# A change to a kernel

A Trainium2 kernel in Tile for eight cores. Each change is traced through the code before it is run; then its result is given, and at the end why.

## The inputs

From the reference program:

~~~python
D_MODEL = 1024
BATCH = 1
SEQ = 512
DEPTH = 1
D_CONV = 512
CONV_GROUPS = 8
CONV_WIDTH = 3
HG_HEADS = 4
HG_KD = 128
HG_VD = 128
D_HG = HG_HEADS * HG_KD
D_MIX = D_CONV + D_HG
D_IN = 3 * D_CONV + 4 * D_HG
CHUNK = 32
PEER_HEADS = 8
N_KEYS = 128
N_EXPERTS = N_KEYS * N_KEYS
D_QUERY = 256
HALF_Q = D_QUERY // 2
PEER_TOPK = 16
TOKEN_BLOCK = 128
EPS = 1e-6
kernel_name = "hymba_conv_hgrn2_peer_block"
_drawn_inputs = setup_float32
def setup_float32(seed: int = 0) -> dict:
    key = jax.random.key(0)
    ks = jax.random.split(key, 16)
    f32 = jnp.float32
    nrm = lambda k, shp: jax.random.normal(k, shp, f32)
    return {
        "x": nrm(ks[0], (BATCH, SEQ, D_MODEL)),
        "norm_mix": 1.0 + 0.02 * nrm(ks[1], (DEPTH, D_MODEL)),
        "w_in": nrm(ks[2], (DEPTH, D_MODEL, D_IN)) * D_MODEL ** -0.5,
        "conv_w": nrm(ks[3], (DEPTH, CONV_WIDTH, D_CONV)) * CONV_WIDTH ** -0.5,
        "conv_gain": 1.0 + 0.02 * nrm(ks[4], (DEPTH, D_CONV)),
        "hg_lb_logits": 0.1 * nrm(ks[5], (DEPTH + 1, D_HG)),
        "hg_gain": 1.0 + 0.02 * nrm(ks[6], (DEPTH, HG_VD)),
        "w_out": nrm(ks[7], (DEPTH, D_MIX, D_MODEL)) * D_MIX ** -0.5,
        "norm_ffn": 1.0 + 0.02 * nrm(ks[8], (DEPTH, D_MODEL)),
        "peer_wq": nrm(ks[9], (DEPTH, D_MODEL, PEER_HEADS * D_QUERY)) * D_MODEL ** -0.5,
        "peer_keys": nrm(ks[10], (DEPTH, PEER_HEADS, 2, N_KEYS, HALF_Q)) * HALF_Q ** -0.5,
        "peer_u": nrm(ks[11], (DEPTH, N_EXPERTS, D_MODEL)) * D_MODEL ** -0.5,
        "peer_v": nrm(ks[12], (DEPTH, N_EXPERTS, D_MODEL)) * PEER_HEADS ** -0.5,
        "norm_f": 1.0 + 0.02 * nrm(ks[13], (D_MODEL,)),
    }
def setup_float32(seed=0):
    import zlib
    import numpy as np
    out = dict(_drawn_inputs(seed))
    spreads = {}
    factors = {'conv_gain': 8.456,
     'hg_lb_logits': 5.408,
     'hg_gain': 12.493,
     'norm_ffn': 8.644,
     'norm_f': 7.547}
    for name, (base, spread) in spreads.items():
        noise = np.random.default_rng([zlib.crc32(name.encode()), seed]).standard_normal(out[name].shape)
        drawn = base * np.exp(spread * noise) if base else spread * noise
        out[name] = __import__('jax').numpy.asarray(drawn.astype(out[name].dtype))
    for name, factor in factors.items():
        out[name] = (out[name] * factor).astype(out[name].dtype)
    return out
def setup_inputs():
    return {k: jnp.asarray(v).astype(jnp.bfloat16) for k, v in setup_float32(0).items()}
~~~

## The kernel

This version passes the check below.

~~~python
import math
from contextlib import ExitStack
from concourse import mybir
import concourse.bass as bass
BF = mybir.dt.bfloat16
F32 = mybir.dt.float32
U32 = mybir.dt.uint32
U16 = mybir.dt.uint16
U8 = mybir.dt.uint8
AF = mybir.ActivationFunctionType
OP = mybir.AluOpType
EPS = 1e-6
G8 = [list(range(8))]
ALL = ("core_a", "core_b", "hbm")
def input_shard_spec():
    return {
        "conv_w": (None, None, ALL),
        "conv_gain": (None, ALL),
        "hg_lb_logits": (None, ("core_a", "core_b")),
        "hg_gain": (None, "hbm"),
        "peer_wq": (None, None, ALL),
        "peer_keys": (None, ALL, None, None, None),
        "peer_u": (None, ALL, None),
        "peer_v": (None, ALL, None),
    }
NB = 1
TB = 512 // NB
TO = 64 // NB
ND = 128 // TO
DW = 1024 // ND
NJ = DW // 128
NT = TB // 128
NC = TB // 32
GB = 4 // NB
CB = [(0, 1, 16), (1, 1, 8), (2, 2, 5), (4, 4, 3), (8, 8, 1)]
NCAND = sum(na * nb for _, na, nb in CB)
def kernel(tc, ins, outs):
    nc = tc.nc
    with ExitStack() as st:
        body(st, tc, nc, ins, outs)
def body(st, tc, nc, ins, outs):
    cst = st.enter_context(tc.sbuf_pool(name="cst", bufs=1))
    wk = st.enter_context(tc.sbuf_pool(name="wk", bufs=1))
    mstack = ExitStack()
    mp = mstack.enter_context(tc.sbuf_pool(name="mp", bufs=1))
    ps = st.enter_context(tc.psum_pool(name="ps", bufs=1))
    dr = st.enter_context(tc.tile_pool(name="dr", bufs=1, space=bass.MemoryType.DRAM))
    def bank(name, k, dt=F32):
        return ps.tile([128, 512 if dt == F32 else 1024], dt, name=name, tag=f"k{k}", bufs=1)
    def after(later, *earlier):
        for e in earlier:
            tc.add_manual_dep(later.ins, e.ins.name, mybir.DependencyInfo(mybir.DependencyClass.NoSync, mybir.DependencyReason.DATA), reason="order")
        return later
    class InOrder:
        def __init__(self, eng):
            self.eng, self.last = eng, None
        def __getattr__(self, name):
            fn = getattr(self.eng, name)
            def call(*a, **k):
                got = fn(*a, **k)
                if self.last is not None:
                    after(got, self.last)
                self.last = got
                return got
            return call
    ve, ac, pe = InOrder(nc.vector), InOrder(nc.scalar), InOrder(nc.tensor)
    prm = cst.tile([24, 128], BF, name="prm")
    ve.memset(prm[:], 0.0)
    ac.preload_act_table_set("sigmoid_and_others")
    def coll(o, i, op=None, stream=None, **kw):
        red = "reduce" in kw
        with tc.collective(replica_groups=G8, shared_outs=[o], shared_ins=[i] if red else [], sems=1, stream=stream) as cc:
            if red:
                kw["op"] = op
            inc = cc.remote_dma_broadcast_einops(o, i, remote_sem=cc.sems[0], **kw)
            cc.wait_inc(cc.sems[0], inc, acquire=[o], acquire_for_writing=[i] if red else [])
    x_in = ins["x"][0]
    xt = mp.tile([128, 4, 1024], BF, name="xt")
    for t in range(4):
        nc.sync.dma_start(out=xt[:, t], in_=x_in[t * 128:(t + 1) * 128, :])
    nc.sync.dma_start(out=prm[0:8, :], in_=ins["norm_mix"][0].rearrange("(a b) -> a b", b=128))
    nc.sync.dma_start(out=prm[8:16, :], in_=ins["norm_ffn"][0].rearrange("(a b) -> a b", b=128))
    pid = nc.sync.partition_id()
    hid = pid // 2
    wt = mp.tile([128, 8, 576], BF, name="wt")
    wr = ins["w_in"][0].rearrange("(k p) c -> p k c", p=128)
    for dst, off, n, idx in ((0, 2048, 128, hid), (256, 512, 64, pid), (320, 2560, 64, pid), (128, 1536, 128, hid),
                             (384, 0, 64, pid), (448, 3072, 64, pid), (512, 1024, 64, pid)):
        nc.sync.dma_start(out=wt[:, :, dst:dst + n], in_=wr[:, :, bass.ds(idx * n + off, n)])
    wq = mp.tile([128, 8, 256], BF, name="wq")
    nc.sync.dma_start(out=wq[:], in_=ins["peer_wq"][0].rearrange("(k p) c -> p k c", p=128))
    kys = mp.tile([128, 2, 128], BF, name="kys")
    nc.sync.dma_start(out=kys[:], in_=ins["peer_keys"][0, 0].rearrange("t n d -> n t d"))
    vs = wk.tile([128, 16, 1024], BF, name="vs")
    u_src = ins["peer_u"][0].rearrange("(i e) d -> e i d", e=128)
    v_src = ins["peer_v"][0].rearrange("(i e) d -> e i d", e=128)
    for c4 in range(2):
        nc.sync.dma_start(out=vs[:, c4 * 4:(c4 + 1) * 4], in_=u_src[:, c4 * 4:(c4 + 1) * 4])
    xown = mp.tile([128, DW], BF, name="xown")
    for d in range(ND):
        nc.sync.dma_start(out=xown[d * TO:(d + 1) * TO, :], in_=x_in[bass.ds(pid * TO, TO), d * DW:(d + 1) * DW])
    wo = mp.tile([128, 8, 1024], BF, name="wo")
    for hf in range(2):
        nc.sync.dma_start(out=wo[hf * 64:(hf + 1) * 64],
                          in_=ins["w_out"][0, hf * 512:(hf + 1) * 512].rearrange("(r p) d -> p r d", p=64))
    gf = cst.tile([64, 256], BF, name="gf")
    for h in range(2):
        nc.sync.dma_start(out=gf[h * 32:(h + 1) * 32], in_=ins["norm_f"].rearrange("(f h c) -> h f c", f=2, h=2)[h]
                          .unsqueeze(0).to_broadcast([16, 2, 256]))
    gp = InOrder(nc.gpsimd)
    idn = cst.tile([128, 128], BF, name="idn")
    gp.memset(idn[:], 0.0)
    gp.affine_select(idn[:], idn[:], pattern=[[-1, 128]], compare_op=OP.not_equal, fill=1.0, base=0, channel_multiplier=1)
    gp.dma_start(out=prm[20:22, :], in_=ins["hg_lb_logits"][:, :])
    gp.dma_start(out=prm[16:19, 0:64], in_=ins["conv_w"][0])
    gp.dma_start(out=prm[19:20, 0:64], in_=ins["conv_gain"][:, :])
    gp.dma_start(out=prm[22:23, 64:128], in_=ins["hg_gain"][:, :])
    mhalf = cst.tile([128, 4], F32, name="mhalf")
    gp.memset(mhalf[:], -0.5)
    qsc = cst.tile([128, 1], F32, name="qsc")
    gp.memset(qsc[:], -0.5 * math.log(128.0))
    epst = cst.tile([128, 1], F32, name="epst")
    gp.memset(epst[:], EPS)
    def late_constants():
        ones = cst.tile([128, 64], BF, name="ones")
        gp.memset(ones[:], 1.0)
        rmask = cst.tile([128, 16, 32], F32, name="rmask")
        gp.memset(rmask[:], 1.0)
        gp.memset(rmask[:, :, 0:1], 0.0)
        mask4 = cst.tile([128, 4], BF, name="mask4")
        gp.memset(mask4[:], 1.0)
        gp.affine_select(mask4[:], mask4[:], pattern=[[-32, 4]], compare_op=OP.is_ge, fill=0.0, base=0, channel_multiplier=1)
        gp.affine_select(mask4[:], mask4[:], pattern=[[32, 4]], compare_op=OP.is_ge, fill=0.0, base=31, channel_multiplier=-1)
        cmask = cst.tile([128, 128], BF, name="cmask")
        gp.memset(cmask[:], 1.0)
        gp.affine_select(cmask[:], cmask[:], pattern=[[1, 128]], compare_op=OP.is_ge, fill=0.0, base=0, channel_multiplier=-1)
        for j in range(1, 4):
            gp.affine_select(cmask[:, j * 32:(j + 1) * 32], cmask[:, j * 32:(j + 1) * 32], pattern=[[0, 32]],
                             compare_op=OP.is_ge, fill=0.0, base=-32 * j, channel_multiplier=1)
        pairm = cst.tile([128, ND, TO], F32, name="pairm")
        gp.memset(pairm[:], 0.0)
        for k in range(ND):
            gp.affine_select(pairm[:], pairm[:], pattern=[[0, ND], [-1, TO]], compare_op=OP.not_equal, fill=1.0,
                             base=-TO * k, channel_multiplier=1)
        pair8 = cst.tile([64, 2, 16, 2], F32, name="pair8")
        gp.memset(pair8[:], 0.0)
        for h in range(2):
            for f in range(2):
                gp.affine_select(pair8[:], pair8[:], pattern=[[0, 2], [-2, 16], [0, 2]], compare_op=OP.not_equal, fill=1.0,
                                 base=-32 * h - f, channel_multiplier=1)
        return ones, rmask, mask4, cmask, pairm, pair8
    ht = mp.tile([128, 8, TB], BF, name="ht")
    ss = mp.tile([128, NT], F32, name="ss")
    rs = mp.tile([128, NT], F32, name="rs")
    def sumsq(t, lo, hi, eng, acc):
        junk = mp.tile([128, 1024], BF, name="junk", bufs=2)
        if eng is ac:
            ac.activation(junk[:, lo:hi], xt[:, t, lo:hi], AF.Square, accum_out=acc)
        else:
            ve.scalar_tensor_tensor(junk[:, lo:hi], xt[:, t, lo:hi], 1.0, xt[:, t, lo:hi], op0=OP.mult, op1=OP.mult, accum_out=acc)
    sumsq(0, 0, 1024, ac, ss[:, 0:1])
    sumsq(1, 0, 1024, ve, ss[:, 1:2])
    ve.tensor_scalar(rs[:, 0:2], ss[:, 0:2], 1.0 / 1024, EPS, op0=OP.mult, op1=OP.add)
    gp.tensor_tensor(rs[:, 0:2], rs[:, 0:2], mhalf[:, 0:2], op=OP.pow)
    sumsq(2, 0, 1024, ac, ss[:, 2:3])
    sumsq(3, 0, 1024, ve, ss[:, 3:4])
    ac.activation(xt[:, 0], xt[:, 0], AF.Copy, scale=rs[:, 0:1])
    ve.tensor_scalar(xt[:, 1], xt[:, 1], rs[:, 1:2], None, op0=OP.mult)
    ve.tensor_scalar(rs[:, 2:4], ss[:, 2:4], 1.0 / 1024, EPS, op0=OP.mult, op1=OP.add)
    gp.tensor_tensor(rs[:, 2:4], rs[:, 2:4], mhalf[:, 0:2], op=OP.pow)
    tps = [bank("tp", k2, BF) for k2 in range(4)]
    def x_transposes(ts):
        for k2 in range(4):
            for kk in range(2):
                for t in ts:
                    o0 = kk * 512 + t * 128
                    k = k2 * 2 + kk
                    pe.transpose(tps[k2][:, o0:o0 + 128], xt[:, t, k * 128:(k + 1) * 128], idn[:])
    x_transposes((1,))
    x_transposes((0,))
    ve.tensor_scalar(xt[:, 2], xt[:, 2], rs[:, 2:3], None, op0=OP.mult)
    ve.tensor_scalar(xt[:, 3], xt[:, 3], rs[:, 3:4], None, op0=OP.mult)
    pp = bank("pp", 7, BF)
    pe.transpose(pp[:, 0:24], prm[:], idn[0:24, 0:24])
    prc = cst.tile([128, 24], F32, name="prc")
    ve.tensor_copy(prc[:], pp[:, 0:24])
    lbd = cst.tile([128, 3], F32, name="lbd")
    ve.tensor_sub(lbd[:, 1:2], prc[:, 20:21], prc[:, 21:22])
    ac.activation(lbd[:, 0:1], lbd[:, 1:2], AF.Sigmoid)
    x_transposes((2, 3))
    ones, rmask, mask4, cmask, pairm, pair8 = late_constants()
    dg = cst.tile([64, 3, 64], BF, name="dg")
    for j in range(3):
        gp.tensor_scalar(dg[:, j], idn[0:64, 0:64], prc[0:64, 16 + j:17 + j], None, op0=OP.mult)
    for k in (0, 2, 1, 3, 4, 6, 5, 7):
        src = tps[k // 2][:, k % 2 * 512:(k % 2 + 1) * 512]
        if k in (2, 3, 6):
            ac.activation(ht[:, k], src, AF.Copy, scale=prc[:, k:k + 1])
        else:
            ve.tensor_scalar(ht[:, k], src, prc[:, k:k + 1], None, op0=OP.mult)
    ve.tensor_scalar(lbd[:, 1:2], lbd[:, 0:1], -1.0, 1.0, op0=OP.mult, op1=OP.add)
    ve.tensor_scalar(lbd[:, 2:3], lbd[:, 0:1], -1.0, None, op0=OP.add)
    mh = wk.tile([128, 8, 256], BF, name="mh")
    wqT = mp.tile([128, 2, 8, 128], BF, name="wqT")
    kyT = mp.tile([128, 2, 128], BF, name="kyT")
    def evac(eng, out, in_):
        if eng is ac:
            ac.activation(out, in_, AF.Copy)
        else:
            ve.tensor_copy(out, in_)
    tqs = {}
    def wq_turn(p, k_):
        tqs[p] = bank("tq", k_, BF)
        for k in range(8):
            pe.transpose(tqs[p][:, k * 128:(k + 1) * 128], wq[:, k, p * 128:(p + 1) * 128], idn[:])
    def wq_keep(p, eng):
        evac(eng, wqT[:, p].rearrange("p a b -> p (a b)"), tqs[p][:])
    def prep_ky(k_, eng):
        tp = bank("tky", k_, BF)
        for p in range(2):
            pe.transpose(tp[:, p * 128:(p + 1) * 128], kys[:, p], idn[:])
        evac(eng, kyT[:].rearrange("p a b -> p (a b)"), tp[:, 0:256])
    pms = {}
    def mh_mul(k, k_):
        pm = pms[k] = bank("pm", k_)
        for kk in range(2):
            for p in range(2):
                o0 = kk * 256 + p * 128
                pe.matmul(pm[:, o0:o0 + 128], lhsT=wqT[:, p, k + kk], rhs=kyT[:, p], start=True, stop=True)
    def mh_keep(k, eng):
        evac(eng, mh[:, k:k + 2].rearrange("p a b -> p (a b)"), pms[k][:])
    ut = wk.tile([128, 16, 8, 128], BF, name="ut")
    hold = []
    tus = {}
    def u_turn(i, k_):
        tus[i] = bank("tu", k_, BF)
        for k in range(8):
            pe.transpose(tus[i][:, k * 128:(k + 1) * 128], vs[:, i, k * 128:(k + 1) * 128], idn[:])
    def u_keep(i, eng):
        evac(eng, ut[:, i].rearrange("p a b -> p (a b)"), tus[i][:])
    def proj_part(p, c0, m, k0, k1):
        for k in range(k0, k1):
            pe.matmul(p[0:m, 0:TB], lhsT=wt[:, k, c0:c0 + m], rhs=ht[:, k], start=(k == 0), stop=(k == 7))
    def proj(c0, m, name, tag):
        p = bank(name, tag)
        for k in range(8):
            pe.matmul(p[0:m, 0:TB], lhsT=wt[:, k, c0:c0 + m], rhs=ht[:, k], start=(k == 0), stop=(k == 7))
        return p
    pf = proj(0, 128, "pf", 4)
    sf = mp.tile([128, TB], F32, name="sf")
    ac.activation(sf[:], pf[:, 0:TB], AF.Sigmoid)
    ac.preload_act_table_set("natural_log_exp_and_others")
    kh = mp.tile([128, TB], F32, name="kh")
    ve.tensor_scalar(kh[:], sf[:], lbd[:, 2:3], lbd[:, 1:2], op0=OP.mult, op1=OP.add)
    lf = mp.tile([128, TB], F32, name="lf")
    ac.activation(lf[:], sf[:], AF.Ln, bias=lbd[:, 0:1], scale=lbd[:, 1:2])
    phv = proj(256, 128, "phv", 7)
    vT = mp.tile([128, TB], BF, name="vT")
    ve.tensor_copy(vT[:], phv[:, 0:TB])
    gc = mp.tile([128, TB], F32, name="gc")
    ve.tensor_tensor_scan(gc[:], rmask[:].rearrange("p a b -> p (a b)")[:, 0:TB], lf[:], 0.0, op0=OP.mult, op1=OP.add)
    pq = bank("pq", 5)
    proj_part(pq, 128, 128, 0, 4)
    tv = bank("tv", 0, BF)
    for t in range(NT):
        pe.transpose(tv[:, t * 64:(t + 1) * 64], vT[64:128, t * 128:(t + 1) * 128], idn[64:128, 64:128])
    proj_part(pq, 128, 128, 4, 8)
    vn = mp.tile([128, NT, 64], BF, name="vn")
    ac.activation(vn[:].rearrange("p a b -> p (a b)"), tv[:, 0:NT * 64], AF.Copy)
    em = mp.tile([128, TB], F32, name="em")
    ac.activation(em[:], gc[:], AF.Exp, scale=-1.0)
    eg = mp.tile([128, TB], F32, name="eg")
    ac.activation(eg[:], gc[:], AF.Exp, bias=qsc[:])
    ac.preload_act_table_set("silu_and_others")
    vb = mp.tile([128, NT, 4, 64], BF, name="vb")
    dec = mp.tile([128, 32, NC], F32, name="dec")
    gp.memset(dec[:, :, 0:1], 0.0)
    pay = mp.tile([128, 8, 2, TO], BF, name="pay")
    gp.memset(pay[0:64, :, 1], 0.0)
    for t in range(NT):
        (ve if t < 2 else gp).tensor_tensor(vb[:, t], vn[:, t].unsqueeze(1).to_broadcast([128, 4, 64]),
                                            mask4[:].unsqueeze(2).to_broadcast([128, 4, 64]), op=OP.mult)
    gp.tensor_scalar(dec[:, :, 1:NC], eg[:].rearrange("p (n c) -> p n c", c=32)[:, 0:NC - 1, 31:32]
                     .rearrange("p n o -> p o n").to_broadcast([128, 32, NC - 1]), 128.0 ** 0.5, None, op0=OP.mult)
    kd = mp.tile([128, TB], BF, name="kd")
    ve.tensor_mul(kd[:], kh[:], em[:])
    pcg = bank("pcg", 6)
    proj_part(pcg, 384, 128, 0, 5)
    tk = bank("tk", 1, BF)
    for t in range(NT):
        pe.transpose(tk[:, t * 128:(t + 1) * 128], kd[:, t * 128:(t + 1) * 128], idn[:])
    proj_part(pcg, 384, 128, 5, 8)
    kn = mp.tile([128, NT, 128], BF, name="kn")
    ve.tensor_copy(kn[:].rearrange("p a b -> p (a b)"), tk[:, 0:TB])
    sst = mp.tile([128, 64, NC], BF, name="sst")
    kvp, kvs = [], []
    for v2 in range(2):
        kv = bank("kv", 2 + v2)
        kvs.append(kv[:, 0:32 * NC].rearrange("p (v n) -> p n v", n=NC))
        ve.memset(kvs[v2][:, 0], 0.0)
        kvp.append(kv)
    for v2 in range(2):
        for t in range(NT):
            n = 4 if t < NT - 1 else 3
            pe.matmul(kvs[v2][:, 1 + 4 * t:1 + 4 * t + n], lhsT=kn[:, t], rhs=vb[:, t, 0:n, v2 * 32:(v2 + 1) * 32],
                      start=True, stop=True, skip_group_check=True)
    pb = bank("pb", 0)
    proj_part(pb, 512, 64, 0, 8)
    bb = mp.tile([64, TB], F32, name="bb")
    sq = mp.tile([128, TB], F32, name="sq")
    ac.activation(sq[:], pq[:, 0:TB], AF.Silu)
    def state_scan(v2):
        ve.tensor_tensor_scan(sst[:, v2 * 32:(v2 + 1) * 32].rearrange("p v n -> p (v n)"), kvp[v2][:, 0:32 * NC],
                              dec[:].rearrange("p a b -> p (a b)"), 0.0, op0=OP.add, op1=OP.mult)
    uu = mp.tile([64, TB + 2], BF, name="uu")
    ve.memset(uu[:, 0:2], 0.0)
    ve.tensor_mul(uu[:, 2:], vT[0:64], pcg[0:64, 0:TB])
    sg = mp.tile([128, TB], F32, name="sg")
    ac.activation(sg[64:128], pcg[64:128, 0:TB], AF.Silu)
    ac.preload_act_table_set("natural_log_exp_and_others")
    qd = mp.tile([128, TB], BF, name="qd")
    ve.tensor_mul(qd[:], sq[:], eg[:])
    state_scan(0)
    pa = bank("pa", 4)
    for t in range(NT):
        pe.matmul(pa[:, t * 128:(t + 1) * 128], lhsT=kd[:, t * 128:(t + 1) * 128],
                  rhs=qd[:, t * 128:(t + 1) * 128], start=True, stop=True)
    state_scan(1)
    at = mp.tile([128, NT, 128], BF, name="at")
    ve.tensor_tensor(at[:], pa[:, 0:TB].rearrange("p (a b) -> p a b", b=128),
                     cmask[:].unsqueeze(1).to_broadcast([128, NT, 128]), op=OP.mult)
    pc = bank("pc", 7)
    for j in range(3):
        pe.matmul(pc[0:64, 0:TB], lhsT=dg[:, j], rhs=uu[:, j:j + TB], start=(j == 0), stop=(j == 2))
    ac.activation(bb[:], pb[0:64, 0:TB], AF.Copy)
    yy = mp.tile([64, TB], F32, name="yy")
    ve.tensor_mul(yy[:], bb[:], pc[0:64, 0:TB])
    po = bank("po", 5)
    for n in range(NC):
        pe.matmul(po[64:128, n * 32:(n + 1) * 32], lhsT=sst[:, :, n], rhs=qd[:, n * 32:(n + 1) * 32],
                  start=(n == 0), stop=False, skip_group_check=True)
    y2 = mp.tile([64, TB], BF, name="y2")
    ac.activation(y2[:], yy[:], AF.Square)
    psy = bank("psy", 6)
    pe.matmul(psy[0:64, 0:TB], lhsT=ones[0:64], rhs=y2[:], start=True, stop=True)
    for t in range(NT):
        pe.matmul(po[64:128, t * 128:(t + 1) * 128], lhsT=vn[:, t], rhs=at[:, t], start=False, stop=(t == NT - 1),
                  skip_group_check=True)
    ry = mp.tile([64, TB], F32, name="ry")
    ac.activation(ry[:], psy[0:64, 0:TB], AF.Ln, bias=epst[0:64], scale=1.0 / 64)
    o2 = mp.tile([128, TB], BF, name="o2")
    ac.activation(o2[64:128], po[64:128, 0:TB], AF.Square)
    ac.activation(ry[:], ry[:], AF.Exp, scale=-0.5)
    pss = bank("pss", 2)
    pe.matmul(pss[64:128, 0:TB], lhsT=ones[64:128], rhs=o2[64:128], start=True, stop=True)
    ve.scalar_tensor_tensor(pay[64:128, :, 0], po[64:128, 0:TB].rearrange("p (s t) -> p s t", s=8), prc[64:128, 22:23],
                            sg[64:128].rearrange("p (s t) -> p s t", s=8), op0=OP.mult, op1=OP.mult)
    ac.activation(pay[64:128, :, 1], pss[64:128, 0:TB].rearrange("p (s t) -> p s t", s=8), AF.Copy)
    ve.scalar_tensor_tensor(pay[0:64, :, 0], yy[:].rearrange("p (s t) -> p s t", s=8), prc[0:64, 19:20],
                            ry[:].rearrange("p (s t) -> p s t", s=8), op0=OP.mult, op1=OP.mult)
    mr = mp.tile([128, 8, 2, TO], BF, name="mr")
    coll(mr[:].rearrange("p r c t -> p r (c t)"), pay[:].rearrange("p s c t -> p s (c t)"), stream="a", rearrange="R p S f -> S p R f")
    u_turn(0, 3)
    u_turn(1, 4)
    wq_turn(0, 1)
    wq_turn(1, 0)
    for i, k_ in ((2, 2), (3, 6), (4, 7)):
        u_turn(i, k_)
    u_keep(0, ac)
    wq_keep(0, ve)
    wq_keep(1, ve)
    u_keep(1, ac)
    s2 = mp.tile([128, 4, TO], F32, name="s2")
    mv = mr[64:128].rearrange("p (h e) c t -> p h e c t", e=2)
    ve.tensor_add(s2[64:128], mv[:, :, 0, 1], mv[:, :, 1, 1])
    ac.activation(s2[64:128], s2[64:128], AF.Ln, bias=epst[64:128], scale=1.0 / 128)
    ac.activation(s2[64:128], s2[64:128], AF.Exp, scale=-0.5)
    prep_ky(1, ve)
    mx = mp.tile([128, 8, TO], BF, name="mx")
    gp.tensor_copy(vs[:].rearrange("p (c i) d -> p c i d", i=4)[:, 2:4, 0, 0:1], mr[:, 0:2, 0, 0:1])
    for c4 in range(2, 4):
        nc.sync.dma_start(out=vs[:, c4 * 4:(c4 + 1) * 4], in_=u_src[:, c4 * 4:(c4 + 1) * 4])
    gp.tensor_copy(mx[0:64], mr[0:64, :, 0])
    for e in range(2):
        ve.tensor_mul(mx[64:128].rearrange("p (h e) t -> p h e t", e=2)[:, :, e], mv[:, :, e, 0], s2[64:128])
    u_turn(5, 3)
    mh_mul(0, 0)
    mh_mul(2, 1)
    u_keep(2, ve)
    u_keep(5, ac)
    mh_keep(0, ac)
    u_keep(3, ve)
    u_keep(4, ve)
    px = bank("px", 5)
    for r in range(8):
        for d in range(ND):
            pe.matmul(px[d * TO:(d + 1) * TO, 0:DW], lhsT=mx[:, r], rhs=wo[:, r, d * DW:(d + 1) * DW],
                      start=(r == 0), stop=(r == 7))
    u_turn(6, 2)
    u_turn(7, 6)
    x1 = mp.tile([128, DW], F32, name="x1")
    s1 = mp.tile([128, 2], F32, name="s1")
    junk = mp.tile([128, 1024], BF, name="junk", bufs=2)
    hv2 = [slice(z * (DW // 2), (z + 1) * (DW // 2)) for z in range(2)]
    for z in range(2):
        ve.tensor_add(x1[:, hv2[z]], xown[:, hv2[z]], px[:, hv2[z]])
        ac.activation(junk[:, hv2[z]], x1[:, hv2[z]], AF.Square, accum_out=s1[:, z:z + 1])
    pr = bank("pr", 5)
    for z in range(2):
        pe.matmul(pr[:, 0:1], lhsT=pairm[:].rearrange("p a b -> p (a b)"), rhs=s1[:, z:z + 1], start=(z == 0), stop=(z == 1))
    u_turn(8, 7)
    mh_keep(2, ve)
    u_keep(6, ve)
    r1 = mp.tile([128, 1], F32, name="r1")
    ac.activation(r1[:], pr[:, 0:1], AF.Ln, bias=epst[:], scale=1.0 / 1024)
    ac.activation(r1[:], r1[:], AF.Exp, scale=-0.5)
    ac.preload_act_table_set("gelu_and_others")
    h2 = mp.tile([128, DW], BF, name="h2")
    KS = [[d * NJ + 2 * z + j for d in range(ND) for j in range(2)] for z in range(2)]
    hx = []
    for z in range(2):
        ve.tensor_scalar(h2[:, hv2[z]], x1[:, hv2[z]], r1[:], None, op0=OP.mult)
        pt = bank("pt", 3 + z, BF)
        for j in range(2):
            pe.transpose(pt[:, j * 128:(j + 1) * 128], h2[:, (2 * z + j) * 128:(2 * z + j + 1) * 128], idn[:])
        hx.append(pt)
    hap = []
    for z in range(2):
        hs = mp.tile([128, 4, TO], BF, name=f"hs{z}")
        for d in range(1):
            ve.tensor_tensor(hs[:].rearrange("p (d j) t -> p j d t", j=2),
                             hx[z][:, 0:256].rearrange("p (j d t) -> p j d t", d=ND, j=2),
                             prc[:, 8:16].rearrange("p (d z j) -> p z j d", z=2, j=2)[:, z].unsqueeze(3).to_broadcast([128, 2, ND, TO]),
                             op=OP.mult)
        hz = wk.tile([128, 8, 4, TO], BF, name=f"ha{z}")
        coll(hz[:].rearrange("p r k t -> p r (k t)"), hs[:].rearrange("p k t -> p (k t)"), stream=f"b{z}", repeat="R p f -> S p R f")
        hap.append(hz)
    xd = dr.tile([TO, 1024], F32, name="xd")
    for d in range(ND):
        nc.sync.dma_start(out=xd[:, d * DW:(d + 1) * DW], in_=x1[d * TO:(d + 1) * TO, :])
    xf = wk.tile([64, GB, 256], F32, name="xf")
    for h in range(2):
        nc.sync.dma_start(out=xf[h * 32:(h + 1) * 32], in_=xd[:].rearrange("(g t) (f h c) -> h (t f) g c", g=GB, f=2, h=2)[h])
    u_turn(9, 2)
    u_turn(10, 0)
    u_turn(11, 1)
    u_keep(7, ac)
    u_keep(8, ve)
    mh_mul(4, 6)
    mh_mul(6, 7)
    u_keep(9, ve)
    u_keep(10, ve)
    u_keep(11, ac)
    mh_keep(4, ve)
    mh_keep(6, ac)
    mstack.close()
    w2 = st.enter_context(tc.sbuf_pool(name="w2", bufs=2, reuse_waits="tile"))
    iox = w2.tile([128, 128, 16], BF, name="iox", bufs=1)
    gp.iota(iox[:], [[1, 128], [0, 16]], base=0, channel_multiplier=0, allow_small_or_imprecise_dtypes=True)
    R = [dict() for _ in range(GB)]
    def score(g):
        sc = bank("sc", (0, 3, 6, 2)[g])
        hg = w2.tile([128, 2, 4, 8, 16], BF, name="hg", bufs=4)
        for z in range(2):
            (ve if g < 2 else gp).tensor_copy(hg[:, z], hap[z][:, :, :, g * 16:(g + 1) * 16].rearrange("p r k t -> p k r t"))
        for z in range(2):
            for n in range(4):
                pe.matmul(sc[:, 0:256], lhsT=hg[:, z, n].rearrange("p r t -> p (r t)"), rhs=mh[:, KS[z][n]],
                          start=(z == 0 and n == 0), stop=(z == 1 and n == 3))
        R[g]["sc"] = sc
    def route1(g):
        sc = R[g]["sc"]
        tv = w2.tile([128, 2, 16], F32, name="tv")
        ti = w2.tile([128, 2, 16], U32, name="ti")
        sc2 = w2.tile([128, 2, 128], F32, name="sc2")
        tf = w2.tile([128, 2, 16], F32, name="tf")
        cd = w2.tile([128, NCAND], F32, name="cd")
        code = w2.tile([128, NCAND, 2], U16, name="code")
        m16 = w2.tile([128, 16], F32, name="m16")
        cd2 = w2.tile([128, NCAND], F32, name="cd2")
        nm = w2.tile([128, 1], F32, name="nm")
        th = w2.tile([128, NCAND], F32, name="th")
        R[g].update(cd=cd, code=code, m16=m16, th=th, nm=nm)
        s = [sc[:, p * 128:(p + 1) * 128] for p in range(2)]
        for p in range(2):
            yield ve.max(tv[:, p, 0:8], s[p])
        for p in range(2):
            yield ve.match_replace(sc2[:, p], tv[:, p, 0:8], s[p], -3e38)
            yield ve.max_index(ti[:, p, 0:8], tv[:, p, 0:8], s[p])
        for p in range(2):
            yield ve.max(tv[:, p, 8:16], sc2[:, p])
        o0 = 0
        for a0, na, nb in CB:
            n = na * nb
            shp = [128, na, nb]
            ca = tv[:, 0, a0:a0 + na].unsqueeze(2).to_broadcast(shp)
            cb_ = tv[:, 1, 0:nb].unsqueeze(1).to_broadcast(shp)
            yield ve.tensor_tensor(cd[:, o0:o0 + n].rearrange("p (a b) -> p a b", b=nb), ca, cb_, op=OP.add)
            o0 += n
        yield ve.max_index(ti[:, 0, 8:16], tv[:, 0, 8:16], sc2[:, 0])
        yield ve.max(m16[:, 0:8], cd[:])
        yield ve.max_index(ti[:, 1, 8:16], tv[:, 1, 8:16], sc2[:, 1])
        yield ve.tensor_scalar(nm[:], m16[:, 0:1], -0.5, None, op0=OP.mult)
        yield ve.match_replace(cd2[:], m16[:, 0:8], cd[:], -3e38)
        yield ve.tensor_scalar(tf[:, 0], ti[:, 0], 256.0, None, op0=OP.mult)
        yield ve.tensor_copy(tf[:, 1], ti[:, 1])
        yield ve.max(m16[:, 8:16], cd2[:])
        o0 = 0
        for a0, na, nb in CB:
            n = na * nb
            shp = [128, na, nb]
            ia = tf[:, 0, a0:a0 + na].unsqueeze(2).to_broadcast(shp)
            ib = tf[:, 1, 0:nb].unsqueeze(1).to_broadcast(shp)
            yield ve.tensor_tensor(code[:, o0:o0 + n, 0].rearrange("p (a b) -> p a b", b=nb), ia, ib, op=OP.add)
            o0 += n
    def route_tanh(g):
        ac.activation(R[g]["th"][:], R[g]["cd"][:], AF.Tanh, bias=R[g]["nm"][:], scale=0.5)
    def route2(g):
        cd, code, m16, th = (R[g][n] for n in ("cd", "code", "m16", "th"))
        dn = w2.tile([128, NCAND], F32, name="dn")
        zz = w2.tile([128, 1], F32, name="zz")
        sel = w2.tile([128, 16], F32, name="sel")
        cf2 = w2.tile([128, NCAND], F32, name="cf2")
        lst = w2.tile([128, 3, 16], BF, name="lst")
        R[g]["lst"] = lst
        yield ve.tensor_scalar(dn[:], th[:], -1.0, 1.0, op0=OP.mult, op1=OP.add)
        yield ve.reciprocal(dn[:], dn[:])
        yield ve.scalar_tensor_tensor(th[:], th[:], 1.0, dn[:], op0=OP.add, op1=OP.mult)
        yield ve.scalar_tensor_tensor(code[:, :, 1].bitcast(BF), cd[:], m16[:, 15:16], th[:], op0=OP.is_ge, op1=OP.mult, accum_out=zz[:])
        cf = code[:].rearrange("p a b -> p (a b)").bitcast(F32)
        yield ve.max(sel[:, 0:8], cf)
        yield ve.reciprocal(zz[:], zz[:])
        yield ve.match_replace(cf2[:], sel[:, 0:8], cf, 0.0)
        yield ve.max(sel[:, 8:16], cf2[:])
        sb8 = sel[:].bitcast(U8).rearrange("p (k c) -> p k c", c=4)
        yield ve.tensor_copy(lst[:, 0], sb8[:, :, 1])
        yield ve.tensor_copy(lst[:, 1], sb8[:, :, 0])
        yield ve.tensor_scalar(lst[:, 2], sel[:].bitcast(BF).rearrange("p (k c) -> p k c", c=2)[:, :, 1], zz[:], None, op0=OP.mult)
    def weave(*gens):
        gens = list(gens)
        while gens:
            gens = [x for x in gens if next(x, None) is not None]
    def send_list(g):
        lst = R[g]["lst"]
        tp = bank("tl", 1, BF)
        for c in range(3):
            pe.transpose(tp[0:16, c * 128:(c + 1) * 128], lst[:, c], idn[:])
        ls = w2.tile([16, 8, 3, 16], BF, name="ls")
        ac.activation(ls[:].rearrange("k s c t -> k c s t"), tp[0:16, 0:384].rearrange("k (c s t) -> k c s t", c=3, s=8), AF.Copy)
        lr = w2.tile([128, 3, 16], BF, name="lr")
        coll(lr[:].rearrange("p c t -> p (c t)"), ls[:].rearrange("k s c t -> k s (c t)"), stream="l", rearrange="R k S f -> S (R k) f")
        R[g]["lr"] = lr
    def route3(g):
        lr = R[g]["lr"]
        e1 = w2.tile([128, 128, 16], BF, name="e1")
        e2 = w2.tile([128, 128, 16], BF, name="e2")
        shp = [128, 128, 16]
        ve.tensor_tensor(e2[:], iox[:], lr[:, 1].unsqueeze(1).to_broadcast(shp), op=OP.is_equal)
        ve.tensor_tensor(e1[:], iox[:], lr[:, 0].unsqueeze(1).to_broadcast(shp), op=OP.is_equal)
        (nc.gpsimd if g < 2 else ve).tensor_tensor(e1[:], e1[:], lr[:, 2].unsqueeze(1).to_broadcast(shp), op=OP.mult)
        R[g]["e"] = (e1, e2)
    def weights(g, t4):
        e1, e2 = R[g]["e"]
        if t4 == 0:
            R[g]["wtl"] = w2.tile([128, 8, 16, 16], BF, name="wtl")
        wtl = R[g]["wtl"]
        pw = bank("pw", 3 if t4 % 2 else 0)
        for tt in range(4):
            t = t4 * 4 + tt
            pe.matmul(pw[:, tt * 128:(tt + 1) * 128], lhsT=e2[:, :, t], rhs=e1[:, :, t], start=True, stop=True)
        ac.activation(wtl[:].rearrange("p s i t -> p (s i) t")[:, :, t4 * 4:(t4 + 1) * 4].rearrange("p i t -> p t i"),
                      pw[:].rearrange("p (t i) -> p t i", t=4), AF.Copy)
        if t4 < 3:
            return
        wr_ = w2.tile([128, 8, 16, 16], BF, name="wr_", bufs=4)
        coll(wr_[:].rearrange("p r i t -> p r (i t)"), wtl[:].rearrange("p s i t -> p s (i t)"), stream="w", rearrange="R p S f -> S p R f")
        R[g]["w"] = wr_
    ag = w2.tile([128, 16, TB], BF, name="ag", bufs=1)
    def upart(i, z):
        if z == 0:
            pus[i] = bank("pu", 7 if i == 2 else (5, 4)[i % 2])
        for n in range(4):
            pe.matmul(pus[i][:, 0:TB].rearrange("p (g r t) -> p g r t", g=GB, r=8), lhsT=ut[:, i, KS[z][n]],
                      rhs=hap[z][:, :, n].rearrange("p r (g t) -> p g r t", g=GB), start=(z == 0 and n == 0),
                      stop=(z == 1 and n == 3))
        if z == 1:
            ac.activation(ag[:, i], pus[i][:, 0:TB], AF.Gelu)
    pus = {}
    def upass(i):
        upart(i, 0)
        upart(i, 1)
    def weigh(g, lo, hi):
        if lo == 0:
            R[g]["wv"] = w2.tile([128, 16, 8, 16], BF, name="wv")
        ve.tensor_tensor(R[g]["wv"][:, lo:hi], ag[:, lo:hi, g * 128:(g + 1) * 128].rearrange("p i (r t) -> p i r t", r=8),
                         R[g]["w"][:, :, lo:hi].rearrange("p r i t -> p i r t"), op=OP.mult)
    def vpass(g, h, middle=None):
        wv = R[g]["wv"]
        if h == 0:
            R[g]["yb"] = w2.tile([128, 1024], BF, name="yb")
            R[g]["yr"] = w2.tile([64, 256], BF, name="yr")
        yb, yr = R[g]["yb"], R[g]["yr"]
        def product(py, cols, n):
            for i in range(16):
                pe.matmul(py, lhsT=wv[:, i].rearrange("p r t -> p (r t)"),
                          rhs=vs[:, i].rearrange("p (f h c) -> p h f c", f=2, h=2)[:, h, cols], start=(i == 0), stop=(i == 15))
                if i == n and middle:
                    middle()
        if g == GB - 1 and h == 1:
            for f in range(2):
                py = bank("py", (7, 3)[f])
                product(py[:, 0:256], f, 99)
                evac(ac if f == 0 else ve, yb[:, 512 + f * 256:768 + f * 256], py[:, 0:256])
                if f == 0 and middle:
                    middle()
        else:
            py = bank("py", 6 + h)
            product(py[:].rearrange("p (f c) -> p f c", f=2), slice(0, 2), 5)
            evac(ac if h == 0 else ve, yb[:, h * 512:(h + 1) * 512], py[:])
        coll(yr[h * 32:(h + 1) * 32], yb[:, h * 512:(h + 1) * 512], op=OP.add, stream=f"r{h}",
             reduce="R (S p) (f c) -> S (p f) c", sizes={"S": 8, "f": 2})
    def final(g):
        xo = w2.tile([64, 256], F32, name="xo")
        jk = w2.tile([64, 256], F32, name="jk")
        sx = w2.tile([64, 1], F32, name="sx")
        for h in range(2):
            z = slice(h * 32, (h + 1) * 32)
            ve.tensor_add(xo[z], xf[z, g], R[g]["yr"][z])
            ve.scalar_tensor_tensor(jk[z], xo[z], 1.0, xo[z], op0=OP.mult, op1=OP.mult, accum_out=sx[z])
        pr = bank("pr", 1)
        pe.matmul(pr[0:64, 0:1], lhsT=pair8[:].rearrange("p a b c -> p (a b c)"), rhs=sx[:], start=True, stop=True)
        rx = w2.tile([64, 1], F32, name="rx")
        ac.activation(rx[:], pr[0:64, 0:1], AF.Ln, bias=epst[0:64], scale=1.0 / 1024)
        ac.activation(rx[:], rx[:], AF.Exp, scale=-0.5)
        of = w2.tile([64, 256], BF, name="of")
        ve.scalar_tensor_tensor(of[:], xo[:], rx[:], gf[:], op0=OP.mult, op1=OP.mult)
        oa = w2.tile([64, 8, 256], BF, name="oa")
        coll(oa[:], of[:], stream=f"g{g % 2}", repeat="R p f -> S p R f")
        for h in range(2):
            dst = outs[0][0].rearrange("(r j t) (f h c) -> j h (t f) r c", r=8, j=GB, f=2, h=2)[g, h]
            (nc.sync if h == 0 else nc.scalar).dma_start(out=dst, in_=oa[h * 32:(h + 1) * 32])
    u = iter(range(16))
    def us(n):
        for _ in range(n):
            upass(next(u))
    first = [next(u) for _ in range(3)]
    for i in first:
        upart(i, 0)
    ve.tensor_copy(vs[:].rearrange("p (c i) d -> p c i d", i=4)[:, 0:3, 0, 0:1], hap[1][:, 0, 0:3, 0:1])
    score(0)
    score(1)
    for i in first:
        upart(i, 1)
    u_turn(12, 1)
    u_keep(12, ac)
    for c4 in range(3):
        nc.sync.dma_start(out=vs[:, c4 * 4:(c4 + 1) * 4], in_=v_src[:, c4 * 4:(c4 + 1) * 4])
    weave(route1(0), route1(1))
    score(2)
    score(3)
    u_turn(13, 7)
    u_keep(13, ac)
    us(1)
    u_turn(14, 1)
    u_keep(14, ac)
    us(1)
    u_turn(15, 7)
    u_keep(15, ac)
    nc.sync.dma_start(out=vs[:, 12:16], in_=v_src[:, 12:16])
    route_tanh(0)
    route_tanh(1)
    weave(route2(0), route2(1))
    us(1)
    send_list(0)
    send_list(1)
    weave(route1(2), route1(3))
    us(3)
    route_tanh(2)
    route_tanh(3)
    route3(0)
    us(1)
    weave(route2(2), route2(3))
    us(1)
    send_list(2)
    send_list(3)
    route3(1)
    us(1)
    route3(2)
    weights(0, 0); weights(0, 1); us(1); weights(0, 2); weights(0, 3); us(1)
    route3(3)
    weights(1, 0); weights(1, 1); us(1); weights(1, 2); weights(1, 3)
    weigh(0, 0, 8)
    us(1)
    weights(2, 0); weights(2, 1)
    weigh(0, 8, 16)
    weights(2, 2); weights(2, 3)
    ac.preload_act_table_set("natural_log_exp_and_others")
    for g in range(GB):
        vpass(g, 0, (lambda: weights(3, 0) or weights(3, 1)) if g == 0 else None)
        if g == 0:
            weights(3, 2)
            weights(3, 3)
            weigh(1, 0, 16)
        vpass(g, 1, (lambda: final(g - 1)) if g else None)
        if g < 2:
            weigh(g + 2, 0, 16)
    final(GB - 1)
~~~

## The check

Each version is built for the chip and then run in the instruction-level simulator with its race detector on. The run must end, and the outputs must be finite and agree with the reference within bounds. A version can fail by a data race, a semaphore race, a deadlock, NaN or inf, wrong values, a read of memory that it has not written, or a refusal by the build. The simulator fills memory that was never written with NaN and refuses most reads of bytes that still belong to an earlier tile. Tile gives a tile its slot at its first write; tiles of one tag take their slots in the order in which the code first writes them, while other ready work may be reordered; a deadlock over slots is found when the kernel is built.

## Change 1, to the kernel above

~~~diff
--- before.py
+++ after.py
@@ -360,10 +360,10 @@
                             ry[:].rearrange("p (s t) -> p s t", s=8), op0=OP.mult, op1=OP.mult)
     mr = mp.tile([128, 8, 2, TO], BF, name="mr")
     coll(mr[:].rearrange("p r c t -> p r (c t)"), pay[:].rearrange("p s c t -> p s (c t)"), stream="a", rearrange="R p S f -> S p R f")
+    wq_turn(0, 1)
+    wq_turn(1, 0)
     u_turn(0, 3)
     u_turn(1, 4)
-    wq_turn(0, 1)
-    wq_turn(1, 0)
     for i, k_ in ((2, 2), (3, 6), (4, 7)):
         u_turn(i, k_)
     u_keep(0, ac)
@@ -661,24 +661,24 @@
     u_turn(13, 7)
     u_keep(13, ac)
     us(1)
+    route_tanh(0)
+    route_tanh(1)
+    weave(route2(0), route2(1))
+    us(1)
     u_turn(14, 1)
     u_keep(14, ac)
     us(1)
     u_turn(15, 7)
     u_keep(15, ac)
     nc.sync.dma_start(out=vs[:, 12:16], in_=v_src[:, 12:16])
-    route_tanh(0)
-    route_tanh(1)
-    weave(route2(0), route2(1))
-    us(1)
     send_list(0)
     send_list(1)
     weave(route1(2), route1(3))
-    us(3)
+    us(2)
     route_tanh(2)
     route_tanh(3)
     route3(0)
-    us(1)
+    us(2)
     weave(route2(2), route2(3))
     us(1)
     send_list(2)
~~~

### Trace

1. Hunks in order.
   - Hunk 1: after the stream "a" `coll`, `wq_turn(0, 1)` and `wq_turn(1, 0)` now precede `u_turn(0, 3)` and `u_turn(1, 4)`. PSUM tags k1, k0, k3, k4; tiles `tq`, `tu`.
   - Hunk 2a: `route_tanh(0)`, `route_tanh(1)`, `weave(route2(0), route2(1))` and one `us(1)` move ahead of `u_turn(14, 1)`. Tags `th`, `dn`, `zz`, `sel`, `cf2`, `lst`; banks 4 and 5.
   - Hunk 2b: `us(3)` becomes `us(2)`, and the `us(1)` after `route3(0)` becomes `us(2)`. Buffers `ag`, `ut`; banks 4 and 5.

2. Hunk 1, slots. Does any one tag see its tiles in a new order? k1 has `tk`, then `tq` 0; k0 has `pb`, then `tq` 1; k3 has the second `kv`, then `tu` 0; k4 has `pa`, then `tu` 1. Each sequence is the old one, as the swapped calls use four different tags.

3. Hunk 1, releases. `tk` is freed by `ve.tensor_copy(kn...)`, `pb` by `ac.activation(bb[:], pb[0:64, 0:TB], AF.Copy)`, `kv` by `state_scan(1)`, `pa` by the `at` multiply. All are written above the `coll`, and none reads a result of the swapped transposes. The `pe` chain simply runs 16 wq transposes before 16 u transposes. `wq` and `vs[:, 0:2]` come from early DMAs, still Tile-tracked reads. The evacuations that follow, `u_keep(0, ac)`, `wq_keep(0, ve)`, `wq_keep(1, ve)`, `u_keep(1, ac)`, all come after both turns, so `tqs[0]`, `tqs[1]`, `tus[0]` and `tus[1]` exist.

4. Iterator count. Do 16 passes still occur, with no StopIteration? `first` takes 0, 1, 2. Then: `us(1)` 3; moved `us(1)` 4; after `u_keep(14, ac)` 5; `us(2)` 6, 7; `us(2)` 8, 9; after route2 10; after `route3(1)` 11; within weights(0) 12 and 13; within weights(1) 14; after `weigh(0, 0, 8)` 15. The total is 16. `weigh(0, 0, 8)` needs ag 0–7 and `weigh(0, 8, 16)` follows pass 15.

5. Is every `ut[:, i]` written first? Pass 4 now precedes `u_keep(14, ac)`, but `ut[:, 4]` came from `u_keep(4, ve)`. Pass 5 uses `u_keep(5, ac)`. Passes 12–15 fall well after `u_keep(15, ac)`.

6. `vs` overwrite. Could the v DMA into `vs[:, 12:16]` beat a u transpose? `u_turn(14, 1)` and `u_turn(15, 7)` both remain above that `dma_start`, so Tile records their reads and the write waits.

7. Banks after hunk 2. k1: `tu` 12, `tu` 14, `tl` 0, `tl` 1. k7: `pu` 2, `tu` 13, `tu` 15. k5: pu 4, 6, 8; k4: pu 3, 5, 7, 9. All orders stay. `bank("pu", ...)` for 5 waits for Gelu 3; Gelu 3 precedes the tanh pair on ScalarE.

8. Does the moved tanh create a cycle? The new ScalarE order is keep 13, Gelu 3, tanh 0, tanh 1, Gelu 4, keep 14, Gelu 5, keep 15, then the `ls` copies. Tanh 0 waits on `cd` and `nm` from `weave(route1(0), route1(1))`, which waits on `score(0)` and `score(1)`, earlier on TensorE. Those need `hg` copies on `ve`, earlier still. Route2 waits on tanh; nothing it waits on sits below it. The chain goes backward only.

9. Two-slot tags. `cd`, `code`, `m16`, `nm` of g=2 take slots of g=0, whose last readers are tanh 0 and route2(0), both above `weave(route1(2), route1(3))`. `th` is first written by tanh in order 0, 1, 2, 3. `lst` of g=2 follows the `send_list(0)` transposes. `sel` and `dn` have only route2 readers. Tanh output `th` is written before `yield ve.tensor_scalar(dn[:], th[:], ...)`, a tracked cross-engine read.

10. Hunk 2b. Pass 8 moves past tanh 2, tanh 3 and `route3(0)`. It touches only `ut`, `hap` and `ag`; tanh 2 depends on route1(2), traced above. `route3(0)` waits for collective l0, whose sender `send_list(0)` lies above and needs no later pass. Collectives still occur in the order l0, l1, l2, l3, w0, so semaphore use per stream is unaltered.

11. Tables. Tanh now lies between Gelu 3 and Gelu 4 rather than 5 and 6. The Trainium skill says the compiler back end puts a table load before every activation that needs one, so a switch costs time only.

12. Weighing: every slice's write and read order is preserved, operands and shapes are unaltered, and space does not grow. The riskiest new placement is the tanh pair ahead of keep 14 on the in-order ScalarE chain; it closes at `weave(route1(0), route1(1))`, which stands above it and depends on nothing below. A pass is expected.

Verdict before the run: it passes the check (chance of passing: 95 in 100).

### Result

The version passed the check.

## Why change 1 passed

A near version read memory that it had not written, or went out of bounds:

~~~text
concourse.bass_interp.WorkerFailure: Worker process crashed during simulation: 3 (exit code 1), 4 (exit code 1), 7 (exit code 1), 8 (exit code 1)
Worker 3 raised RuntimeError: Attempt to read data for sbuf tensor ag_691 (id: 77) accessed memory that's potentially conflicting with
- wq_128 (line 90, id: 9)
(The other workers' errors are in this exception's `raised`, and on stderr.)
~~~

From that version to this one:

~~~diff
--- before.py
+++ after.py
@@ -661,4 +661,5 @@
     u_turn(13, 7)
     u_keep(13, ac)
+    us(1)
     route_tanh(0)
     route_tanh(1)
~~~

The change moves and resizes `us(...)` calls, and each call draws passes from one iterator, `u = iter(range(16))`. Only `upart(i, 1)` writes `ag[:, i]`, so those calls and the three passes of `first` must add up to 16 before `weigh(0, 8, 16)` reads `ag[:, 8:16]`.

Here they do. `first` takes 0 to 2, the `us(1)` after `u_keep(13, ac)` takes 3, the moved one 4, the one after `u_keep(14, ac)` 5, the two `us(2)` 6 to 9, and the six later `us(1)` 10 to 15. Cutting `us(3)` to `us(2)` is balanced by raising the `us(1)` after `route3(0)` to `us(2)`.

The near version lacks only the `us(1)` after `u_keep(13, ac)`. Its passes end at 14, so `ag[:, 15]` has no writer. `ag` sits in `w2`, opened after `mstack.close()`, and the message says that a read of `ag_691` met bytes of `wq_128`, a tile of the closed pool `mp`. The reader is likely `weigh(0, 8, 16)`; the message does not name it. The deciding rule is the check's: most reads of bytes that still belong to an earlier tile are refused.

The rest closes too: every PSUM tag keeps its order of tiles, and the earlier tanh waits only on work already issued above it.

On a chip. No chip run of this version is shown, and a pass in the simulator leaves that open.

The trace in hindsight. The forecast was right. Step 4 decided it: its count of 16, with pass 15 ahead of `weigh(0, 8, 16)`, recounts correctly, and the near version shows what 15 passes do. Step 11 is false in "between Gelu 3 and Gelu 4 rather than 5 and 6": in the earlier kernel pass 3 followed `u_keep(13, ac)`, pass 4 followed `u_keep(14, ac)`, and pass 5 came after `weave(route2(0), route2(1))`, so the first tanh pair lay between Gelu 4 and Gelu 5. The conclusion about table loads does not depend on it. Step 10 is too narrow in "It touches only `ut`, `hap` and `ag`": pass 8 also writes and reads its `pu` tile in bank 5, whose order step 7 had checked. Step 12 named the tanh placement as the riskiest, while the near failure lay in the pass count of step 4. The result settles in the simulator that the moved tanh makes no cycle.

To carry over. When calls that draw from a shared iterator are moved or resized, recount the total and check that the last slice is written before the first read that spans it.
